# A change to a kernel

A Trainium2 kernel in raw Bass. Each change is traced through the code before it is run; then its result is given, and at the end why.

## The inputs

From the reference program:

~~~python
D_MODEL = 1024
BATCH = 1
SEQ = 512
DEPTH = 1
GRID_W = 64
CTX_LEN = 256
N_ADA = 6
DIFF_HEADS = 8
DIFF_DH = 64
Q_W = 2 * DIFF_HEADS * DIFF_DH
K_W = 2 * DIFF_HEADS * DIFF_DH
V_W = DIFF_HEADS * 2 * DIFF_DH
ATTN_OUT = V_W
Q_BLK = 128
ROPE_BASE = 10000.0
SGU_CHUNK = 128
SGU_GROUPS = 8
SGU_W = 1024
SGU_GROUP_W = SGU_W // SGU_GROUPS
Z_W = 2 * SGU_W
GATE_W = 2 * D_MODEL
IN_W = Q_W + K_W + V_W + Z_W + GATE_W
PEER_HEADS = 8
PEER_N_KEYS = 128
PEER_N_EXPERTS = PEER_N_KEYS * PEER_N_KEYS
PEER_TOPK = 16
PEER_PK_DIM = 128
PEER_Q_DIM = 2 * PEER_PK_DIM
PEER_BLK = 128
RMS_EPS = 1e-6
DEPTH_2 = 2
N_MIXERS = 2
RWKV_HEAD = 64
RWKV_HEADS = D_MODEL // RWKV_HEAD
DECAY_LORA = 64
AAA_LORA = 64
MV_LORA = 32
GATE_LORA = 160
GN_EPS = 64e-5
N_RWKV_BRANCHES = 6
ATT_HEADS = 16
QK_HEAD = 64
V_HEAD = 64
Q_LORA = 256
KV_LORA = 128
IDX_HEADS = 8
IDX_DIM = 64
TOPK_MAX = 256
Q_BLOCK = 128
DSA_IN = Q_LORA + KV_LORA + IDX_DIM + IDX_HEADS
REL_BUCKETS = 32
REL_MAX_DIST = 128
def setup_inputs(seed=0):
    out = dict(first_inputs(seed))
    for name, value in second_inputs(seed + 1).items():
        if name != "x":
            out[name + "_2"] = value
    return out
def setup_inputs(seed=0):
    import zlib
    import numpy as np
    out = dict(_drawn_inputs(seed))
    spreads = {}
    factors = {'g_pre_mix': 4.968,
     'g_post_mix': 6.045,
     'g_post_ffn': 8.0,
     'b_gate': 8.0,
     'lambda_q1': 4.087,
     'lambda_q2': 8.0,
     'lambda_k2': 3.921,
     'subln_g': 7.364,
     'sgu_ln_g': 7.849,
     'sgu_ln_b': 7.892,
     'sgu_b': 7.763,
     'rwkv_w1_2': 5.348,
     'rwkv_w2_2': 5.242,
     'rwkv_a0_2': 5.475,
     'rwkv_k_k_2': 8.0,
     'rwkv_k_a_2': 5.014,
     'rwkv_lnx_g_2': 8.0,
     'rwkv_lnx_b_2': 8.0,
     'dsa_q_norm_g_2': 8.0,
     'dsa_kv_norm_g_2': 8.0,
     'dsa_kidx_g_2': 8.0,
     'dsa_kidx_b_2': 8.0,
     'ffn_conv_b_2': 5.959}
    for name, (base, spread) in spreads.items():
        noise = np.random.default_rng([zlib.crc32(name.encode()), seed]).standard_normal(out[name].shape)
        drawn = base * np.exp(spread * noise) if base else spread * noise
        out[name] = __import__('jax').numpy.asarray(drawn.astype(out[name].dtype))
    for name, factor in factors.items():
        out[name] = (out[name] * factor).astype(out[name].dtype)
    return out
~~~

## The kernel

This version passes the check below. Parts that the changes do not touch are left out, as marked.

~~~python
from contextlib import ExitStack, contextmanager
import numpy as np
import concourse.bass as bass
from concourse import mybir
F32 = mybir.dt.float32
F32R = mybir.dt.float32r
U32 = mybir.dt.uint32
ALU = mybir.AluOpType
ACT = mybir.ActivationFunctionType
AX = mybir.AxisListType
P = 128
D = 1024
T = 512
CTX = 256
KD = D // P
TT = T // P
W = 512
HEADS = 16
DH = 64
LK = T + CTX
# ... lines 21 to 34 left out
        first = min([SEM_BASE, *(sem.num for sem in also)])
        nc.all_engine_barrier(sems_to_clear=range(first, SEM_BASE + len(names)))
def gather_semaphores(nc, ctx, table, slots):
    first = GATHER_BASE[table]
    return [ctx.enter_context(nc.semaphore(f"{table}{n}_rows_loaded", num=first + n)) for n in range(slots)]
class Steps:
    def __init__(self, eng, sem):
        self.eng, self.sem, self.n = eng, sem, 0
    def __call__(self, ins, wait=True):
        ins.then_inc(self.sem, 1)
# ... lines 45 to 49 left out
def tensors(nc, ctx):
    def sb(name, shape, dt=F32):
        return ctx.enter_context(nc.sbuf_tensor(name, shape, dt, allow_name_mangling=True))
    def ps(name, shape, dt=F32):
        return ctx.enter_context(nc.psum_tensor(name, shape, dt, allow_name_mangling=True))
    return sb, ps
def root_reciprocal(pool, steps, out, src, eps, mhalf):
    steps(pool.tensor_scalar(out, src, eps, None, ALU.add))
    return pool.tensor_tensor(out, out, mhalf, ALU.pow)
def over_partitions(row):
    return row.to_broadcast([P, row.shape[1]])
# ... lines 61 to 67 left out
def split_pair(nc, ctx, name, tokens=T):
    sb, _ = tensors(nc, ctx)
    return tuple(sb(f"{name}_{part}", [P, KD, tokens], F32R) for part in ("hi", "lo"))
def split_lo(dve, split, i, acc, hi_done, copied):
    cols = slice(i * P, (i + 1) * P)
    dve.wait_ge(hi_done, i + 1)
    dve.tensor_tensor(split[1][:, :, cols], acc[:, i % 2], split[0][:, :, cols].bitcast(F32), ALU.subtract).then_inc(copied, 1)
def diff_attention(nc, d, split, kept, kept_loaded):
    VH = 8
# ... lines 77 to 88 stand in the diff
        q, k, ident = kept
        keys_kept, queries_kept = kept_loaded
        hold = sb("at_hold", [P, (TT + KT) * D + P])
        v = sb("at_v", [P, KT, D])
        qT = sb("at_qT", [P, KD, T])
# ... lines 94 to 111 stand in the diff
                return q[:, i], qT[:, :, i * P:(i + 1) * P]
# ... lines 113 to 132 stand in the diff
                for n, (what, i) in enumerate(order):
                    if (what, i) == ("q", 0):
                        pe.wait_ge(queries_kept, 16)
                    if n >= 2:
# ... lines 137 to 192 stand in the diff
                    act.activation(tile_of(what, i)[1], turned_out(n), ACT.Copy,
# ... lines 194 to 221 stand in the diff
                for n in range(1, len(order), 2):
                    what, i = order[n]
                    dve.wait_ge(turned, n + 1)
                    if what == "q":
# ... lines 226 to 232 stand in the diff
                step.wait()
                dve.sem_inc(lam_summed, 1)
# ... lines 235 to 241 stand in the diff
                    step(dve.scalar_tensor_tensor(rs[:, 1, m:m + 1], rs[:, 1, m:m + 1], lam[:, 5:6], st[:, m, 2:3],
                                                  ALU.mult, ALU.mult))
                    if m >= 2:
# ... lines 245 to 281 stand in the diff
    U, V, GA, GS, Y = 3 * D, 4 * D, 5 * D, 6 * D, 0
    first_col = [V, V + W, U, U + W, D, D + W, 2 * D, 2 * D + W, 0, W, GA, GA + W, GS, GS + W, Y, Y + W]
    KV, Q = (4, 5, 6, 7), (8, 9)
    tiles = [6 if b in KV else 4 for b in range(NB)]
    before = [sum(tiles[:b]) for b in range(NB + 1)]
    bank_at = [before[b] + (2 + G if b > 4 else 0) + (2 * TT if b > Q[-1] else 0) for b in range(NB)]
    SUM = bank_at[4] + tiles[4]
    MIX, TURN = SUM + 2, bank_at[Q[-1]] + tiles[Q[-1]]
# ... lines 290 to 292 left out
    with phase(nc, "r0_loaded", "r1_loaded", "r2_loaded", "r3_loaded", "r4_loaded", "r5_loaded", "r6_loaded", "r7_loaded",
               "s0_stored", "s1_stored", "s2_stored", "s3_stored", "s4_stored", "s5_stored", "s6_stored", "s7_stored",
               "small_loaded", "w_hi", "w_lo", "slice_used", "unit_done", "gelu_done", "averaged", "rooted", "v_done", "mixed",
               "gated", "turned", "hi_done", "lo_done", "copied", "ga_done", "gs_done", "rotated", "c_loaded", "silu_done",
               "x0_loaded", "x1_loaded", "x2_loaded", "x3_loaded", "x4_loaded", "x5_loaded",
               "a0_loaded", "a1_loaded", "a2_loaded", "a3_loaded", "a0_begun", "a1_begun", "a2_begun", "a3_begun", "squared", "row_rooted", "row_scaled", "row_turned", "row_out",
               "silu_room", "fold_done", "mod_summed", "mod_out", "mod_turned", "mod_added", "h_hi", "h_full", "h_lo",
               "m0_loaded", "m1_loaded", "m2_loaded", "m3_loaded", "added_up", "late_summed", "late_row", "late_stored",
               "pool_steps", "dve_steps") as (
            r0_loaded, r1_loaded, r2_loaded, r3_loaded, r4_loaded, r5_loaded, r6_loaded, r7_loaded,
            s0_stored, s1_stored, s2_stored, s3_stored, s4_stored, s5_stored, s6_stored, s7_stored,
            small_loaded, w_hi, w_lo, slice_used, unit_done, gelu_done, averaged, rooted, v_done, mixed,
            gated, turned, hi_done, lo_done, copied, ga_done, gs_done, rotated, c_loaded, silu_done,
            x0_loaded, x1_loaded, x2_loaded, x3_loaded, x4_loaded, x5_loaded,
            a0_loaded, a1_loaded, a2_loaded, a3_loaded, a0_begun, a1_begun, a2_begun, a3_begun, squared, row_rooted, row_scaled, row_turned, row_out,
            silu_room, fold_done, mod_summed, mod_out, mod_turned, mod_added, h_hi, h_full, h_lo,
            m0_loaded, m1_loaded, m2_loaded, m3_loaded, added_up, late_summed, late_row, late_stored,
            pool_steps, dve_steps), ExitStack() as ctx:
        sb, ps = tensors(nc, ctx)
# ... lines 312 to 314 left out
        with ExitStack() as own:
            early, _ = tensors(nc, own)
            total = early("ip_late", [P, 4, D])
            piece = early("ip_piece", [P, 4, D])
        s = split_pair(nc, ctx, "ip_s")
        with ExitStack() as own:
            early, _ = tensors(nc, own)
            rows = early("ip_rows", [P, XT, D])
            xT = early("ip_xT", [P, KD, LK])
        h = split_pair(nc, ctx, "ip_h", LK)
# ... lines 325 to 337 left out
        st = sb("ip_st", [P, TT, 2, 6])
        mv = sb("ip_mv", [P, TT, 2])
        rs = sb("ip_rs", [P, TT])
        mhalf = sb("ip_mhalf", [P, 1])
        ident = sb("ip_ident", [P, P])
# ... lines 343 to 352 left out
        ss = sb("ip_ss", [P, XT])
# ... lines 354 to 358 left out
        junk = stage[:, 0:2].rearrange("p a w -> p (a w)")
        gs = z[:, :, D:2 * D]
# ... lines 361 to 374 left out
        def free(eng, m):
# ... lines 376 to 382 left out
            elif TURN <= m < TURN + 2 * TT:
                eng.wait_ge(lo_done, (m - TURN) // 2 + 1)
# ... lines 385 to 395 left out
        def row_turn(i):
            return acc[:, i % 2 * 2:i % 2 * 2 + 2, :].rearrange("p b w -> p (b w)").rearrange("p (k t) -> p k t", k=KD)
# ... lines 398 to 400 left out
        with nc.Block() as block:
# ... lines 402 to 557 left out
            def _(act):
# ... lines 559 to 563 left out
                def scale_rows(n):
                    i = row_order[n]
                    act.wait_ge(row_rooted, n + 1)
                    act.activation(rows[:, i], rows[:, i], ACT.Copy, scale=rstd[:, i:i + 1]).then_inc(row_scaled, 1)
                def split_h(u, k):
                    act.activation(h[0][:, k, side(u)], xT[:, k, side(u)], ACT.Identity, bias=vec[:, k, u:u + 1],
                                   scale=gain[:, k, u:u + 1]).then_inc(h_hi, 1)
# ... lines 571 to 623 left out
            def _(pool):
                steps = Steps(pool, pool_steps)
                steps(pool.memset(mhalf[:], -0.5))
                steps(pool.memset(xhalf[:], -0.5))
                for n, i in enumerate(row_order):
                    pool.wait_ge(squared, n + 1)
                    root_reciprocal(pool, steps, rstd[:, i:i + 1], ss[:, i:i + 1], 1e-6, xhalf[:, i:i + 1]).then_inc(row_rooted, 1)
                for n in range(NB * KD):
                    pool.wait_ge(w_hi, n + 1)
                    pool.tensor_tensor(wl[:, n % RING], raw[:, n % RING], wh[:, n % RING].bitcast(F32),
                                       ALU.subtract).then_inc(w_lo, 1)
                    if n == 5 * KD - 1:
                        for i in range(TT):
                            pool.wait_ge(averaged, i + 1)
                            root_reciprocal(pool, steps, rs[:, i:i + 1], mv[:, i, 1:2], 1e-5, mhalf[:]).then_inc(rooted, 1)
            @block.vector
            def _(dve):
# ... lines 641 to 672 left out
                def add_mod(first, last):
                    dve.wait_ge(mod_turned, last // 4)
# ... lines 675 to 680 left out
                    dve.wait_ge(mod_added, last // 4 - 2)
                def lower_h(u, k):
# ... lines 683 to 686 left out
                    dve.tensor_tensor(h[1][:, k, side(u)], at, h[0][:, k, side(u)].bitcast(F32), ALU.subtract).then_inc(h_lo, 1)
                dve.wait_ge(c_loaded, 64)
                dve.tensor_tensor(fold, ident[:, 0:P // 2], ident[:, P // 2:P], ALU.add).then_inc(fold_done, 1)
                for m in range(AB):
                    dve.wait_ge(mod_summed, m + 1)
                    dve.tensor_copy(modr[:, m], acc[:, 4 + m % 2, :]).then_inc(mod_out, 1)
                    if m < 3:
                        for n in (2 * m, 2 * m + 1):
                            i = row_order[n]
                            dve.wait_ge(row_turned, n + 1)
                            dve.tensor_copy(xT[:, :, i * P:(i + 1) * P], row_turn(n)).then_inc(row_out, 1)
# ... lines 698 to 708 left out
                for j in range(4 * KD):
                    k, q = divmod(j, 4)
                    dve.wait_ge(m_loaded[j % 4], 16 * (j // 4 + 1))
                    if k == 0:
                        dve.tensor_scalar(total[:, q], piece[:, j % 4], cs[:, k, 0:1], None, ALU.mult).then_inc(added_up, 1)
                    else:
                        dve.wait_ge(added_up, j - 3)
                        dve.scalar_tensor_tensor(total[:, q], piece[:, j % 4], cs[:, k, 0:1], total[:, q], ALU.mult,
                                                 ALU.add).then_inc(added_up, 1)
                dve.wait_ge(small_loaded, 112)
                for i in range(TT):
                    v = z[:, i, D:2 * D]
                    dve.wait_ge(gelu_done, TT + i + 1)
                    for half in range(2):
                        step(dve.bn_stats(st[:, i, half, :], v[:, half * W:(half + 1) * W]), wait=False)
                    step.wait()
                    dve.bn_aggr(mv[:, i, :], st[:, i].rearrange("p s c -> p (s c)")).then_inc(averaged, 1)
                for i in range(TT):
                    v = z[:, i, D:2 * D]
                    dve.wait_ge(averaged, i + 1)
                    step(dve.scalar_tensor_tensor(v, v, mv[:, i, 0:1], gv[:], ALU.subtract, ALU.mult))
                    dve.wait_ge(rooted, i + 1)
                    dve.scalar_tensor_tensor(v, v, rs[:, i:i + 1], bv[:], ALU.mult, ALU.add).then_inc(v_done, 1)
# ... lines 732 to 744 left out
                for i in range(TT):
                    at = slice(i * P, (i + 1) * P)
                    dve.wait_ge(hi_done, i + 1)
                    dve.tensor_tensor(s[1][:, :, at], turn(i), s[0][:, :, at].bitcast(F32), ALU.subtract).then_inc(lo_done, 1)
                for b in (10, 11, 12, 13):
                    for t in range(TT):
                        dve.wait_ge(unit_done, before[b] + t + 1)
                        out = place(b, t) if b < 12 else gs[:, t, cols(b)]
                        at = (b - 10) * W
                        dve.tensor_tensor(out, bank(bank_at[b] + t), bg[:, at:at + W], ALU.add).then_inc(copied, 1)
                for b in (14, 15):
                    for t in range(TT):
                        dve.wait_ge(unit_done, before[b] + t + 1)
                        dve.wait_ge(gs_done, (b - 14) * TT + t + 1)
                        dve.tensor_tensor(place(b, t), bank(bank_at[b] + t), gs[:, t, cols(b)], ALU.mult).then_inc(copied, 1)
def mix_and_query(nc, d, x, keys_in, keys_loaded):
    CR, QB = 16, 4
    with phase(nc, "a0_loaded", "a1_loaded", "a2_loaded", "a3_loaded", "o0_loaded", "o1_loaded", "c0_loaded", "c1_loaded", "c2_loaded",
# ... lines 763 to 774 stand in the diff
        rows = sb("mq_rows", [P, 2, D])
        gt = sb("mq_gt", [P, D])
        gain = sb("mq_gain", [P, D])
        shift = sb("mq_shift", [P, D])
        junk = sb("mq_junk", [P, D])
        st = sb("mq_st", [P, TT, 4])
        mhalf = sb("mq_mhalf", [P, 1])
# ... lines 782 to 788 stand in the diff
            al = sb("mq_al", [P, KD, D], F32R)
        with ExitStack() as own:
            sb, _ = tensors(nc, own)
            ch = sb("mq_ch", [P, CR, W], F32R)
            cl = sb("mq_cl", [P, CR, W], F32R)
            araw = sb("mq_araw", [P, 4, D])
# ... lines 795 to 799 left out
        acc = ps("mq_acc", [P, 8, W])
# ... lines 801 to 823 left out
        def vec(at):
            return over_partitions(d["mod"][:, at * D:(at + 1) * D])
        with nc.Block() as block:
            @block.sync
            def _(sp):
                def load_a(k):
                    if k >= 4:
                        sp.wait_ge(a_lo, k - 3)
                    sp.dma_start(araw[:, k % 4], wa[:, k]).then_inc(a_loaded[k % 4], 16)
# ... lines 833 to 849 left out
                    sp.wait_ge(x_done, i + 1)
                    sp.dma_start(d["x1"][tok(i), :], xs[i][:]).then_inc(x_stored[i], 16)
                def store_q(n):
# ... lines 853 to 858 stand in the diff
                load_x(0)
                for k in range(4, KD):
                    load_a(k)
# ... lines 862 to 880 left out
                sp.dma_start(d["xm"], rows[:, 0]).then_inc(row_kept, 16)
# ... lines 882 to 898 left out
                for n in range(7, QB * TT):
                    store_q(n)
                    if n == 10:
                        sp.wait_ge(o_done, TT)
# ... lines 903 to 907 left out
                sp.wait_ge(row_kept, 16)
# ... lines 909 to 911 left out
            def _(pe):
# ... lines 913 to 919 left out
                def branch(i):
                    for k in range(KD):
                        wide(A[i], i, k, ah, al, a_done)
# ... lines 923 to 927 left out
                def turn_rows(n, j):
                    pe.wait_ge(rows_ready, j + 1)
                    for k in range(KD):
                        mm = pe.transpose(turn(n)[:, k, :], rows[:, j % 2, k * P:(k + 1) * P], ident[:])
# ... lines 932 to 943 left out
                for k in range(KD):
                    pe.wait_ge(a_lo, k + 1)
                    wide(A[0], 0, k, ah, al, a_done)
                    wide(A[1], 1, k, ah, al, a_done)
# ... lines 948 to 992 left out
                            pe.wait_ge(out_ready, TT + t + 1)
                        query(b, t)
            @block.scalar
# ... lines 996 to 1002 stand in the diff
                def c_split(n):
                    act.wait_ge(c_loaded[n % 4], 16 * (n // 4 + 1))
                    if n < CR:
# ... lines 1006 to 1016 left out
                def square_y(i):
                    act.wait_ge(o_done, i + 1)
                    if i:
                        act.wait_ge(summed, 2 * i)
                    act.activation(halves(junk[:]), pair(O[i]), ACT.Square, scale=D ** -0.5,
                                   accum_out=st[:, i, 0:1]).then_inc(summed, 1)
                def square_x(i):
                    act.wait_ge(x_done, i + 1)
                    act.wait_ge(summed, 2 * i + 1)
                    act.activation(junk[:], xs[i][:], ACT.Square, scale=D ** -0.5, accum_out=st[:, i, 2:3]).then_inc(summed, 1)
# ... lines 1027 to 1034 left out
                    act.activation(stage[:, n % 4], query_bank(b, t), ACT.Copy).then_inc(out_ready, 1)
                act.dma_start(ident[:], d["ident"]).then_inc(vec_loaded, 16)
                act.dma_start(gt[:], vec(2)).then_inc(vec_loaded, 16)
                act.dma_start(rows[:, 0], over_partitions(d["g_post_mix"])).then_inc(vec_loaded, 16)
# ... lines 1039 to 1044 stand in the diff
                for k in range(KD):
                    o_split(k)
                copy_hi(T1[0], 0, 0)
                copy_hi(T1[1], 1, 1)
# ... lines 1049 to 1081 left out
            def _(pool):
                steps = Steps(pool, pool_steps)
                roots = 0
                def o_rest(k):
                    pool.wait_ge(o_hi, k + 1)
                    pool.tensor_tensor(ol[:, k], raw[:, k % 2], oh[:, k].bitcast(F32), ALU.subtract).then_inc(o_lo, 1)
                def c_rest(n):
                    pool.wait_ge(c_hi, n + 1)
                    pool.tensor_tensor(cl[:, n % CR], craw[:, n % 4], ch[:, n % CR].bitcast(F32), ALU.subtract).then_inc(c_lo, 1)
                def root(i, at):
# ... lines 1092 to 1094 left out
                    root_reciprocal(pool, steps, st[:, i, at + 1:at + 2], st[:, i, at:at + 1], 1e-6, mhalf[:]).then_inc(rooted, 1)
                steps(pool.memset(mhalf[:], -0.5))
# ... lines 1097 to 1117 left out
            def _(dve):
                step = Steps(dve, dve_steps)
                def combine(i):
                    c = rows[:, i % 2]
                    dve.wait_ge(a_done, i + 1)
                    dve.wait_ge(gates_loaded, 32 * (i + 1))
                    if i >= 2:
                        dve.wait_ge(turned, i - 1)
                    step(dve.tensor_tensor(halves(c), pair(A[i]), halves(gates[:, 0]), ALU.mult))
                    dve.tensor_tensor(c, c, gates[:, 1], ALU.add).then_inc(rows_ready, 1)
                    dve.wait_ge(rows_ready, i + 1)
                    dve.sem_inc(combined, 1)
                def copy_lo(n, i, j):
                    dve.wait_ge(hi_done, j + 1)
                    dve.tensor_tensor(xl[:, :, tok(i)], turn(n), xh[:, :, tok(i)].bitcast(F32), ALU.subtract).then_inc(lo_done, 1)
                def join(i):
                    r = rows[:, i % 2]
                    dve.wait_ge(rooted, 2 * i + 1)
                    dve.wait_ge(turned, TT + i - 1)
                    if i == 2:
                        dve.wait_ge(row_kept, 16)
                    dve.scalar_tensor_tensor(halves(r), pair(O[i]), st[:, i, 1:2], halves(gt[:]), ALU.mult,
                                             ALU.mult).then_inc(y_read, 1)
                    dve.wait_ge(y_read, i + 1)
                    dve.wait_ge(x_loaded[i], 16 * (1 + i // 3))
                    dve.tensor_tensor(xs[i][:], xs[i][:], r, ALU.add).then_inc(x_done, 1)
                    dve.wait_ge(x_done, i + 1)
# ... lines 1145 to 1153 stand in the diff
                combine(0)
                combine(1)
                combine(2)
                copy_lo(T1[0], 0, 0)
                copy_lo(T1[1], 1, 1)
                combine(3)
# ... lines 1160 to 1171 left out
NK = 128
HK = PH * TK
SEG = 2 * PH
LOW = -3.0e38
RB = 32
ND = T - P
# ... lines 1178 to 1188 left out
    sb, _ = tensors(nc, ctx)
# ... lines 1190 to 1196 left out
def expert_scores(nc, d, x, ut, ut_loaded, total, picked, weight, n_loaded, keyed, first):
# ... lines 1198 to 1209 left out
    with phase(nc, "u0_loaded", "u1_loaded", "u2_loaded", "u3_loaded", "u_hi", "u_lo", "h_done", "gelu_done",
               "h0_stored", "h1_stored", "h2_stored", "h3_stored",
               "row0_loaded", "row1_loaded", "row2_loaded", "row3_loaded", "small_loaded", "squared", "rooted",
               "turned", "turn_copied", "scores_done", "scores_copied", "searched", "maxed",
               "exp_done", "sel_ready", "sel_turned", "sel_copied", "pool_steps", "dve_steps",
# ... lines 1215 to 1222 left out
        sb, ps = tensors(nc, ctx)
        xh, xl = x
        hb = ps("ex_hb", [P, 2, T])
        with ExitStack() as own:
            sb, ps = tensors(nc, own)
            q = sb("ec_q", [P, 2, SEG, NK])
            junk = sb("ec_junk", [P, 2, NK])
            ss = sb("ec_ss", [P, TT, SEG])
            mhalf = sb("ec_mhalf", [P, SEG])
            keys = sb("ec_keys", [P, 2, NK])
            qT = sb("ec_qT", [P, SEG, P])
# ... lines 1234 to 1248 left out
            sc = ps("ec_sc", [P, SEG, NK])
        with ExitStack() as own:
            sb, ps = tensors(nc, own)
# ... lines 1252 to 1255 left out
        sb, ps = tensors(nc, ctx)
# ... lines 1257 to 1262 left out
        ident = sb("ec_ident", [P, P])
        iota = sb("ec_iota", [P, NK])
        row = sb("ex_row", [P, D])
        more = sb("ex_near", [P, NR - TT, D])
# ... lines 1267 to 1274 left out
        with nc.Block() as block:
# ... lines 1276 to 1281 left out
                def step(at, n):
                    sp.wait_ge(u_lo, at + 1)
                    load_u(at + SLOTS, n % SLOTS)
                    store(at - LATE, n - LATE)
# ... lines 1286 to 1381 left out
            def _(act):
# ... lines 1383 to 1392 left out
                def square(i):
                    act.wait_ge(loaded[i], 16)
                    for g in range(SEG):
                        if i * SEG + g >= 2:
                            act.wait_ge(squared, i * SEG + g - 1)
                        act.activation(junk[:, g % 2, :], q[:, i % 2, g, :], ACT.Square, scale=NK ** -0.5,
                                       accum_out=ss[:, i, g:g + 1]).then_inc(squared, 1)
# ... lines 1400 to 1493 left out
            def _(pool):
                steps = Steps(pool, pool_steps)
# ... lines 1496 to 1664 left out
def expert_sums(nc, d, total, picked, weight, n_loaded, keyed, ready, next_in, next_loaded, rows_stored):
    BODY = 2 * GI
    RING = 4
    HALVES = D // W
    OB = (TT - 1) * HALVES
    with phase(nc, "e0_loaded", "e1_loaded", "v0_loaded", "v1_loaded", "v_hi", "v_lo", "gated", "act_hi", "act_lo", "key_done",
# ... lines 1671 to 1675 left out
        sb, ps = tensors(nc, ctx)
# ... lines 1677 to 1681 left out
        ah = sb("es_ah", [P, RING, ND], F32R)
        al = sb("es_al", [P, RING, ND], F32R)
# ... lines 1684 to 1686 left out
        ident = sb("jn_ident", [P, P])
        junk = sb("jn_junk", [P, 2, D])
        st = sb("jn_st", [P, TT, 2])
        mhalf = sb("jn_mhalf", [P, 1])
# ... lines 1691 to 1702 left out
        e_loaded, v_loaded = (e0_loaded, e1_loaded), (v0_loaded, v1_loaded)
        with nc.Block() as block:
# ... lines 1705 to 1771 left out
            def _(act):
# ... lines 1773 to 1785 left out
                def square(i):
                    if i:
                        act.wait_ge(out_done, i)
                    else:
                        act.wait_ge(summed, NK + 1)
                    if i >= 2:
                        act.wait_ge(squared, i - 1)
                    act.activation(junk[:, i % 2], y_row(i), ACT.Square, scale=D ** -0.5, accum_out=st[:, i, 0:1]).then_inc(squared, 1)
# ... lines 1794 to 1806 left out
            def _(pool):
                steps = Steps(pool, pool_steps)
# ... lines 1809 to 1859 left out
        sb, _ = tensors(nc, own)
# ... lines 1861 to 1871 left out
def projected_ffn(nc, d, x, w, n, x_in, x_out, first, onward=None, onward_loaded=None, bias_stored=None):
# ... lines 1873 to 1877 left out
    RING = 4
# ... lines 1879 to 1882 left out
    with phase(nc, "p0_loaded", "p1_loaded", "p2_loaded", "p3_loaded", "p_hi", "p_lo", "rows_loaded", "vec_loaded", "tile_done",
# ... lines 1884 to 1893 left out
        sb, ps = tensors(nc, ctx)
# ... lines 1895 to 1898 left out
        ident = sb("pf_ident", [P, P])
        st = sb("pf_st", [P, 2, TT, 2, 6])
        mv = sb("pf_mv", [P, 2, TT, 2])
        rs = sb("pf_rs", [P, 2, TT])
        mhalf = sb("pf_mhalf", [P, 2])
# ... lines 1904 to 1906 left out
        shim = sb("pf_shim", [P, 72])
# ... lines 1908 to 1915 left out
        if onward:
            lat, kiT, wi, vec, weights = onward
            rb, hot, fb = raw[0:32, 0, 0, 0:AH], raw[0:32, 0, 1, 0:BIAS], raw[0:AH, 1, 0, 0:BIAS]
            with ExitStack() as own:
# ... lines 1920 to 1922 left out
                junk = sb("pf_junk", [P, QL])
# ... lines 1924 to 1953 left out
        with nc.Block() as block:
# ... lines 1955 to 2107 left out
            def _(act):
                def split(count, u):
# ... lines 2110 to 2125 left out
                with act.Fori(0, C // 2) as i:
                    for u in range(2):
                        act.wait_ge(h_done, i * 2 + u + 1)
                        for s in range(2):
                            act.wait_ge(up_done, i * 4 + 2 * u + s + 1)
                            ch = bass.ds(i * 2 + (u + s * C), 1)
                            act.activation(cv[:, u, s, :], up[:, u, s, :], ACT.Identity, bias=cb[:, ch],
                                           scale=cw[:, ch, 2]).then_inc(base_done, 1)
# ... lines 2134 to 2169 left out
            def _(pool):
                steps = Steps(pool, pool_steps)
                def split(b, u):
# ... lines 2173 to 2280 left out
NC_ = T // RC
LOG_DECAY = -float(np.exp(-0.5))
def rwkv_inputs(nc, d, given, low_loaded, rows_stored, carried, gates, stored, slot_loaded, masks_loaded):
# ... lines 2284 to 2290 left out
    with phase(nc, "small_loaded", "ones_loaded", "w0_loaded", "w1_loaded", "w_hi", "w_lo", "mixed", "x_hi", "x_lo", "low_done", "low_ready",
# ... lines 2292 to 2296 left out
        sb, ps = tensors(nc, ctx)
# ... lines 2298 to 2324 left out
        kk, kn, first, c, cp, rc, nrm = (work[:, n, :] for n in range(10, 17))
        sq, b = t1, t2
        acc = ps("ri_acc", [P, 6, T])
        two = ps("ri_two", [P, 2, T])
# ... lines 2329 to 2564 left out
                    def step(ins, wait=True):
                        nonlocal steps
                        ins.then_inc(dve_steps, 1)
                        steps += 1
                        if wait:
                            dve.wait_ge(dve_steps, base + steps)
# ... lines 2571 to 2632 left out
        sb, ps = tensors(nc, ctx)
        bonus, gate, norm = gates
        _, ar01, bk01, vT01, mask2, lmask, emask, eye, ident, _, _ = carried
# ... lines 2636 to 2677 left out
        split = [(c, e, c ^ turn) for turn in range(2) for e in range(NC_) for c in range(2)]
# ... lines 2679 to 3017 left out
        sb, ps = tensors(nc, ctx)
# ... lines 3019 to 3175 left out
        sb, _ = tensors(nc, ctx)
# ... lines 3177 to 3180 left out
AH = 16
IH = 8
QL, KL = 256, 128
# ... lines 3184 to 3191 left out
        sb, ps = tensors(nc, ctx)
# ... lines 3193 to 3228 left out
    N = AH * TT
    SL = 4
    TURN, PV = 3, 4
    ROUNDS = CHOSEN // 8
    tiles = range(1, TT)
# ... lines 3234 to 3244 left out
        sb, ps = tensors(nc, ctx)
        r = sb("ck_r", [P, 2, T])
        sc = sb("ck_sc", [P, TT, T])
        top = sb("ck_top", [P, 2, 8])
        tb = sb("sa_tb", [P, AH, T])
        ident = sb("sa_ident", [P, P])
# ... lines 3251 to 3254 left out
        st = sb("sa_st", [P, N, 2])
        rs = sb("sa_rs", [P, N])
        rows = sb("sa_rows", [P, TT, D])
# ... lines 3258 to 3365 left out
                def logits(n):
                    dve.wait_ge(s_done, n + 1)
                    dve.wait_ge(bias_ready, n + 1)
                    if n >= SL:
                        dve.wait_ge(exp_done, n - SL + 1)
                    dve.tensor_tensor_reduce(lg[:, n % SL, 0:width(n)], sp_[:, n % 4, 0:width(n)], bm[:, n % 2, 0:width(n)], 1.0,
                                             3.0e38, ALU.add, ALU.min, st[:, n, 0:1]).then_inc(logits_done, 1)
# ... lines 3373 to 3424 left out
        sb, _ = tensors(nc, ctx)
        o = {"qT": sb("so_qT", [P, KD, T]), "kT": sb("so_kT", [P, KD, T]), "v": sb("so_v", [P, TT, D]),
             "qiT": sb("so_qiT", [P, IH // 2, T]), "kiT": sb("so_kiT", [P, T]), "wi": sb("so_wi", [P, TT, IH]),
             "am": sb("so_am", [P, TT, T])}
# ... lines 3429 to 3450 left out
        sb, _ = tensors(nc, ctx)
# ... lines 3452 to 3454 left out
        first = [ctx.enter_context(nc.semaphore(f"first_{n}_loaded", num=FIRST_BASE + i)) for i, n in enumerate(("gates", "values"))]
# ... lines 3456 to 3462 left out
        sb, _ = tensors(nc, own)
# ... lines 3464 to 3493 left out
        first = first_slices(nc, late, "fo", FIRST_SPLIT)
# ... lines 3495 to 3498 left out
        first = first_slices(nc, late, "fs", 0)
# ... lines 3500 to 3510 left out
    c = {"ident": np.eye(P, dtype=f), "iota": np.tile(np.arange(P, dtype=f), (P, 1))}
# ... lines 3512 to 3580 left out
~~~

## The check

Each version is built for the chip and then run in the instruction-level simulator with its race detector on. The run must end, and the outputs must be finite and agree with the reference within bounds. A version can fail by a data race, a semaphore race, a deadlock, NaN or inf, wrong values, a read of memory that it has not written, or a refusal by the build. The simulator fills memory that was never written with NaN and refuses most reads of bytes that still belong to an earlier tile. The race detector takes semaphore waits and drains, with what follows from them, as order. Queue order serves between TensorE's matmuls and transposes, except in the row-tile case below; on another engine it does not order a compute instruction's write after an earlier compute instruction's read, whatever the distance. It also counts as data races, when nothing orders them, two engines on one PSUM bank and 32-partition quadrant, reads included; two matmuls from different row tiles of one tiling mode into one bank and quadrant; and two Pool instructions in which different Q7 cores both read or both write the same 16 partitions, the cores being counted from each operand's start partition. A wait on an engine's compute instruction covers its earlier compute instructions. Most reads of SBUF or PSUM bytes last written under another tensor's name are refused, padding included.

## Change 1, to the kernel above

~~~diff
--- before.py
+++ after.py
@@ -77,12 +77,14 @@
     KT = LK // P
     SCALE = DH ** -0.5
     N = VH * TT
+    TURN, PV, SQUARE = 2, 3, 4
+    PIECES = ((0, W, LK), (1, LK - W, LK), (0, 0, W), (1, 0, LK - W))
     with phase(nc, "small_loaded", "turned", "turn_copied",
-               "lam_summed", "lam_exp", "turn_out", "v_loaded", "scores_done", "max_done", "exp_done",
+               "lam_summed", "lam_exp", "turn_out", "v_loaded", "scores_done", "min_done", "exp_done",
                "probs_done", "probs_turned", "probs_copied", "o_done", "o_copied", "squared", "rooted", "rows_done",
                "o_turned", "o_hi", "o_out", "pool_steps", "dve_steps") as (
             small_loaded, turned, turn_copied, lam_summed, lam_exp,
-            turn_out, v_loaded, scores_done, max_done, exp_done, probs_done, probs_turned, probs_copied,
+            turn_out, v_loaded, scores_done, min_done, exp_done, probs_done, probs_turned, probs_copied,
             o_done, o_copied, squared, rooted, rows_done, o_turned, o_hi, o_out, pool_steps,
             dve_steps), ExitStack() as ctx:
         sb, ps = tensors(nc, ctx)
@@ -94,18 +96,18 @@
         kT = sb("at_kT", [P, KD, LK])
         lam4 = sb("at_lam4", [P, 4, DH])
         lam = sb("at_lam", [P, 8])
-        gs = sb("at_gs", [P, P])
         tmp = sb("at_tmp", [P, 2, DH])
         e = sb("at_e", [P, 2, 2, LK])
         a = sb("at_a", [P, 2, LK])
         aT = sb("at_aT", [P, 2, LK])
         st = sb("at_st", [P, N, 4])
         rs = sb("at_rs", [P, 2, N])
-        mhalf = sb("at_mhalf", [P, VH])
+        mhalf = sb("at_mhalf", [P, TT])
         o = sb("at_o", [P, TT, D])
-        ss = sb("at_ss", [P, TT, VH])
-        sc = ps("at_sc", [P, 2, 1024])
-        tr = [ps("at_tr", [P, 1024]), ps("at_ops", [P, 1024])]
+        junk = sb("at_junk", [P, P])
+        ss = sb("at_ss", [P, VH, TT])
+        sc = ps("at_sc", [P, 2, 2 * LK])
+        tr = ps("at_tr", [P, D])
         order = [("c", 0), ("c", 1), ("k", 0), ("k", 1), ("k", 2), ("k", 3), ("q", 0), ("q", 1), ("q", 2), ("q", 3)]
         def tile_of(what, i):
             if what == "q":
@@ -113,20 +115,24 @@
             j = i if what == "c" else 2 + i
             return k[:, j], kT[:, :, j * P:(j + 1) * P]
         def turned_out(n):
-            return tr[n % 2][:].rearrange("p (k t) -> p k t", k=KD)
+            return (tr[:], sc[:, 0, 0:D])[n % 2].rearrange("p (k t) -> p k t", k=KD)
+        def row_turn(i):
+            return (tr[:], sc[:, 0, 0:D], sc[:, 1, 0:D])[i % 3].rearrange("p (k t) -> p k t", k=KD)
+        def logits(n):
+            return sc[:, n % 2].rearrange("p (c k) -> p c k", c=2)
+        out = tr[:, LK:LK + P]
         with nc.Block() as block:
             @block.sync
             def _(sp):
                 sp.dma_start(lam4[:], d["lambda4"].to_broadcast([P, 4 * DH])).then_inc(small_loaded, 16)
-                sp.dma_start(gs[:], over_partitions(d["subln_g"])).then_inc(small_loaded, 16)
                 sp.dma_start(v[:], d["kv"].rearrange("(t p) n -> p t n", p=P)[:, :, D:2 * D]).then_inc(v_loaded, 16)
             @block.gpsimd
             def _(pool):
                 steps = Steps(pool, pool_steps)
                 steps(pool.memset(mhalf[:], -0.5))
-                for i in range(TT):
-                    pool.wait_ge(squared, N - TT + i + 1)
-                    root_reciprocal(pool, steps, ss[:, i], ss[:, i], 1e-6, mhalf[:]).then_inc(rooted, 1)
+                for h in range(VH):
+                    pool.wait_ge(squared, TT * (h + 1))
+                    root_reciprocal(pool, steps, ss[:, h], ss[:, h], 1e-6, mhalf[:]).then_inc(rooted, 1)
             @block.tensor
             def _(pe):
                 pe.wait_ge(keys_kept, 32)
@@ -137,56 +143,52 @@
                         pe.wait_ge((turn_copied, turn_out)[n % 2], n // 2)
                     rows = tile_of(what, i)[0]
                     for c in range(KD):
-                        mm = pe.transpose(tr[n % 2][:, c * P:(c + 1) * P], rows[:, c * P:(c + 1) * P], ident[:])
+                        mm = pe.transpose(turned_out(n)[:, c, :], rows[:, c * P:(c + 1) * P], ident[:])
                     mm.then_inc(turned, 1)
                 pe.wait_ge(turn_copied, len(order) // 2)
                 pe.wait_ge(turn_out, len(order) // 2)
-                for n in range(N + 3):
+                for n in range(N + PV):
                     if n < N:
                         h, i = divmod(n, TT)
-                        for c in range(2):
-                            if n:
-                                pe.wait_ge(exp_done, 2 * (n - 1) + c + 1)
+                        if n >= 2:
+                            pe.wait_ge(exp_done, 2 * (n - 1))
+                        for c, first, last in PIECES:
                             rows = slice(DH * c, DH * c + DH)
-                            lhs = qT[rows, h, i * P:(i + 1) * P]
-                            pe.matmul(sc[:, c, 0:W], lhs, kT[rows, h, 0:W], start=True, stop=True)
-                            pe.matmul(sc[:, c, W:LK], lhs, kT[rows, h, W:LK], start=True,
-                                      stop=True).then_inc(scores_done, 1)
-                    if 2 <= n <= N + 1:
-                        m = n - 2
-                        pe.wait_ge(probs_done, m + 1)
-                        if m:
-                            pe.wait_ge(probs_copied, m)
-                        for c in range(KT):
-                            mm = pe.transpose(tr[0][:, c * P:(c + 1) * P], a[:, m % 2, c * P:(c + 1) * P], ident[:])
-                        mm.then_inc(probs_turned, 1)
-                    if n == 3:
+                            mm = pe.matmul(logits(n)[:, c, first:last], qT[rows, h, i * P:(i + 1) * P], kT[rows, h, first:last],
+                                           start=True, stop=True)
+                        mm.then_inc(scores_done, 1)
+                    if n == PV:
                         pe.wait_ge(v_loaded, 16)
-                    if n >= 3:
-                        m = n - 3
+                    if n >= PV:
+                        m = n - PV
                         h = m // TT
                         pe.wait_ge(probs_copied, m + 1)
-                        if m >= 2:
-                            pe.wait_ge(o_copied, m - 1)
                         for c in range(KT):
-                            mm = pe.matmul(tr[1][:, (m % 2) * W:(m % 2) * W + P], aT[:, m % 2, c * P:(c + 1) * P],
-                                           v[:, c, h * P:(h + 1) * P], start=(c == 0), stop=(c == KT - 1))
+                            mm = pe.matmul(out, aT[:, m % 2, c * P:(c + 1) * P], v[:, c, h * P:(h + 1) * P], start=(c == 0),
+                                           stop=(c == KT - 1))
                         mm.then_inc(o_done, 1)
+                    if TURN <= n < N + TURN:
+                        m = n - TURN
+                        pe.wait_ge(probs_done, m + 1)
+                        for c in range(KT):
+                            if c == W // P and m:
+                                pe.wait_ge(o_copied, m)
+                            mm = pe.transpose(tr[:, c * P:(c + 1) * P], a[:, m % 2, c * P:(c + 1) * P], ident[:])
+                        mm.then_inc(probs_turned, 1)
                 pe.wait_ge(o_copied, N)
+                pe.wait_ge(rows_done, VH)
                 for i in range(TT):
-                    pe.wait_ge(rows_done, i + 1)
-                    if i >= 2:
-                        pe.wait_ge(o_out, i - 1)
+                    if i >= 3:
+                        pe.wait_ge(o_out, i - 2)
                     for c in range(KD):
-                        mm = pe.transpose(tr[i % 2][:, c * P:(c + 1) * P], o[:, i, c * P:(c + 1) * P], ident[:])
+                        mm = pe.transpose(row_turn(i)[:, c, :], o[:, i, c * P:(c + 1) * P], ident[:])
                     mm.then_inc(o_turned, 1)
             @block.scalar
             def _(act):
-                def square(m):
+                def copy_o(m):
                     h, i = divmod(m, TT)
-                    act.wait_ge(o_copied, m + 1)
-                    act.activation(q[:, i, h * P:(h + 1) * P], o[:, i, h * P:(h + 1) * P], ACT.Square, scale=P ** -0.5,
-                                   accum_out=ss[:, i, h:h + 1]).then_inc(squared, 1)
+                    act.wait_ge(o_done, m + 1)
+                    act.activation(o[:, i, h * P:(h + 1) * P], out, ACT.Copy, scale=rs[:, 0, m:m + 1]).then_inc(o_copied, 1)
                 for n in range(0, len(order), 2):
                     what, i = order[n]
                     act.wait_ge(turned, n + 1)
@@ -194,28 +196,26 @@
                                    scale=-SCALE if what == "q" else 1.0).then_inc(turn_copied, 1)
                 act.wait_ge(lam_summed, 1)
                 act.activation(lam[:, 2:4], lam[:, 0:2], ACT.Exp).then_inc(lam_exp, 1)
-                for n in range(N + 2):
-                    if n < N:
-                        if n >= 2:
-                            act.wait_ge(probs_done, n - 1)
-                        for c in range(2):
-                            act.wait_ge(max_done, 2 * n + c + 1)
-                            act.activation(e[:, n % 2, c], sc[:, c, 0:LK], ACT.Exp, bias=st[:, n, c:c + 1], scale=-1.0,
-                                           accum_out=st[:, n, 2 + c:3 + c]).then_inc(exp_done, 1)
-                    if n >= 2:
-                        m = n - 2
+                for n in range(N + PV):
+                    if n >= PV:
+                        m = n - PV
                         act.wait_ge(probs_turned, m + 1)
                         if m >= 2:
                             act.wait_ge(o_done, m - 1)
-                        act.activation(aT[:, m % 2], tr[0][:, 0:LK], ACT.Copy).then_inc(probs_copied, 1)
-                    if n >= 6:
-                        square(n - 6)
-                for m in range(N - 4, N):
-                    square(m)
+                        act.activation(aT[:, m % 2], tr[:, 0:LK], ACT.Copy).then_inc(probs_copied, 1)
+                    if 1 <= n <= N:
+                        m = n - 1
+                        act.wait_ge(min_done, m + 1)
+                        if m >= 2:
+                            act.wait_ge(probs_done, m - 1)
+                        for c in range(2):
+                            act.activation(e[:, m % 2, c], logits(m)[:, c, :], ACT.Exp, bias=st[:, m, c:c + 1], scale=-1.0,
+                                           accum_out=st[:, m, 2 + c:3 + c]).then_inc(exp_done, 1)
+                    if n >= PV:
+                        copy_o(n - PV)
                 for i in range(TT):
                     act.wait_ge(o_turned, i + 1)
-                    act.activation(split[0][:, :, i * P:(i + 1) * P], tr[i % 2][:].rearrange("p (k t) -> p k t", k=KD),
-                                   ACT.Copy).then_inc(o_hi, 1)
+                    act.activation(split[0][:, :, i * P:(i + 1) * P], row_turn(i), ACT.Copy).then_inc(o_hi, 1)
             @block.vector
             def _(dve):
                 step = Steps(dve, dve_steps)
@@ -226,7 +226,7 @@
                         dve.tensor_scalar(tile_of(what, i)[1], turned_out(n), -SCALE, None, ALU.mult).then_inc(turn_out, 1)
                     else:
                         dve.tensor_copy(tile_of(what, i)[1], turned_out(n)).then_inc(turn_out, 1)
-                dve.wait_ge(small_loaded, 32)
+                dve.wait_ge(small_loaded, 16)
                 for c in range(2):
                     step(dve.tensor_tensor_reduce(tmp[:, c], lam4[:, 2 * c], lam4[:, 2 * c + 1], 1.0, 0.0,
                                                   ALU.mult, ALU.add, lam[:, c:c + 1]), wait=False)
@@ -235,7 +235,6 @@
                 dve.wait_ge(lam_exp, 1)
                 step(dve.tensor_tensor(lam[:, 4:5], lam[:, 3:4], lam[:, 2:3], ALU.subtract))
                 step(dve.tensor_scalar(lam[:, 5:6], lam[:, 4:5], -0.2, None, ALU.add))
-                step(dve.tensor_scalar(gs[:], gs[:], 0.8, None, ALU.mult))
                 def combine(m):
                     dve.wait_ge(exp_done, 2 * m + 2)
                     step(dve.reciprocal(rs[:, :, m], st[:, m, 2:4]))
@@ -245,37 +244,40 @@
                         dve.wait_ge(probs_turned, m - 1)
                     dve.scalar_tensor_tensor(a[:, m % 2], e[:, m % 2, 1], rs[:, 1, m:m + 1], e[:, m % 2, 0], ALU.mult,
                                              ALU.add).then_inc(probs_done, 1)
-                def copy_o(m):
+                def square(m):
                     h, i = divmod(m, TT)
-                    dve.wait_ge(o_done, m + 1)
-                    dve.tensor_scalar(o[:, i, h * P:(h + 1) * P], tr[1][:, (m % 2) * W:(m % 2) * W + P],
-                                      rs[:, 0, m:m + 1], None, ALU.mult).then_inc(o_copied, 1)
+                    rows = o[:, i, h * P:(h + 1) * P]
+                    dve.wait_ge(o_copied, m + 1)
+                    if m:
+                        dve.wait_ge(squared, m)
+                    dve.tensor_tensor_reduce(junk[:], rows, rows, 1.0 / P, 0.0, ALU.mult, ALU.add,
+                                             ss[:, h, i:i + 1]).then_inc(squared, 1)
+                def scale_rows(h):
+                    rows = o[:, :, h * P:(h + 1) * P]
+                    dve.wait_ge(rooted, h + 1)
+                    dve.scalar_tensor_tensor(rows, rows, 0.8, ss[:, h].unsqueeze(2).to_broadcast([P, TT, P]), ALU.mult,
+                                             ALU.mult).then_inc(rows_done, 1)
+                scaled = 0
                 for n in range(N):
-                    for c in range(2):
-                        dve.wait_ge(scores_done, 2 * n + c + 1)
-                        dve.tensor_reduce(st[:, n, c:c + 1], sc[:, c, 0:LK], AX.X, ALU.min).then_inc(max_done, 1)
+                    dve.wait_ge(scores_done, n + 1)
+                    dve.tensor_reduce(st[:, n, 0:2], logits(n), AX.X, ALU.min).then_inc(min_done, 1)
                     if n:
                         combine(n - 1)
-                    if n >= 4:
-                        copy_o(n - 4)
-                def rest(i):
+                    if n >= SQUARE:
+                        square(n - SQUARE)
+                    if n >= SQUARE + TT + 2 and (n - SQUARE - 2) % TT == 0:
+                        scale_rows(scaled)
+                        scaled += 1
+                combine(N - 1)
+                for m in range(N - SQUARE, N):
+                    square(m)
+                for h in range(scaled, VH):
+                    scale_rows(h)
+                for i in range(TT):
                     at = slice(i * P, (i + 1) * P)
                     dve.wait_ge(o_hi, i + 1)
-                    dve.tensor_tensor(split[1][:, :, at], tr[i % 2][:].rearrange("p (k t) -> p k t", k=KD),
-                                      split[0][:, :, at].bitcast(F32), ALU.subtract).then_inc(o_out, 1)
-                combine(N - 1)
-                for m in range(N - 4, N):
-                    copy_o(m)
-                dve.wait_ge(o_copied, N)
-                for i in range(TT):
-                    dve.wait_ge(rooted, i + 1)
-                    for h in range(VH):
-                        rows = o[:, i, h * P:(h + 1) * P]
-                        ins = dve.scalar_tensor_tensor(rows, rows, ss[:, i, h:h + 1], gs[:], ALU.mult, ALU.mult)
-                    ins.then_inc(rows_done, 1)
-                    if i:
-                        rest(i - 1)
-                rest(TT - 1)
+                    dve.tensor_tensor(split[1][:, :, at], row_turn(i), split[0][:, :, at].bitcast(F32),
+                                      ALU.subtract).then_inc(o_out, 1)
 def input_products(nc, d, kept, kept_loaded):
     RING, NB, G = 8, 16, 8
     XT, AB, LP = LK // P, 4, 4
@@ -763,12 +765,12 @@
                "c3_loaded", "a_hi", "a_lo", "o_hi", "o_lo", "c_hi", "c_lo", "gates_loaded", "x0_loaded", "x1_loaded", "x2_loaded",
                "vec_loaded", "a_done", "o_done", "c_used", "c_done", "combined", "rows_ready", "turned", "hi_done", "lo_done",
                "summed", "rooted", "y_read", "x_done", "x0_stored", "x1_stored", "x2_stored", "x3_stored", "out_ready", "q0_stored", "q1_stored", "q2_stored", "q3_stored",
-               "row_kept", "pool_steps", "dve_steps") as (
+               "row_kept", "sub_loaded", "pool_steps", "dve_steps") as (
             a0_loaded, a1_loaded, a2_loaded, a3_loaded, o0_loaded, o1_loaded, c0_loaded, c1_loaded, c2_loaded,
             c3_loaded, a_hi, a_lo, o_hi, o_lo, c_hi, c_lo, gates_loaded, x0_loaded, x1_loaded, x2_loaded,
             vec_loaded, a_done, o_done, c_used, c_done, combined, rows_ready, turned, hi_done, lo_done,
             summed, rooted, y_read, x_done, x0_stored, x1_stored, x2_stored, x3_stored, out_ready, q0_stored, q1_stored, q2_stored, q3_stored,
-            row_kept, pool_steps, dve_steps), ExitStack() as ctx:
+            row_kept, sub_loaded, pool_steps, dve_steps), ExitStack() as ctx:
         sb, ps = tensors(nc, ctx)
         xh, xl = x
         xr = sb("mq_x", [P, D])
@@ -782,7 +784,8 @@
         ident = sb("mq_ident", [P, P])
         gates = sb("mq_gates", [P, 2, D])
         raw = sb("mq_raw", [P, 2, D])
-        shim = sb("mq_shim", [P, 104])
+        shim = sb("mq_shim", [P, 102])
+        sub = sb("mq_sub", [P, 2])
         with ExitStack() as own:
             sb, _ = tensors(nc, own)
             ah = sb("mq_ah", [P, KD, D], F32R)
@@ -853,6 +856,7 @@
                     b, t = divmod(n, TT)
                     sp.wait_ge(out_ready, n + 1)
                     sp.dma_start(d["qp"][tok(t), b * W:(b + 1) * W], stage[:, n % 4]).then_inc(q_stored[n % 4], 16)
+                sp.dma_start(sub[:, 0:1], d["subln_g"].rearrange("o p -> p o")).then_inc(sub_loaded, 16)
                 for k in range(4):
                     load_a(k)
                 load_gates(0)
@@ -996,7 +1000,7 @@
             def _(act):
                 def a_split(k):
                     act.wait_ge(a_loaded[k % 4], 16 * (k // 4 + 1))
-                    act.activation(ah[:, k], araw[:, k % 4], ACT.Copy).then_inc(a_hi, 1)
+                    act.activation(ah[:, k], araw[:, k % 4], ACT.Copy, scale=sub[:, 0:1]).then_inc(a_hi, 1)
                 def o_split(k):
                     act.wait_ge(o_loaded[k % 2], 16 * (k // 2 + 1))
                     act.activation(oh[:, k], raw[:, k % 2], ACT.Copy).then_inc(o_hi, 1)
@@ -1039,6 +1043,7 @@
                 act.dma_start(rows[:, 1], over_partitions(d["g_pre_ffn"])).then_inc(vec_loaded, 16)
                 act.dma_start(shift[:], vec(3)).then_inc(vec_loaded, 16)
                 act.dma_start(gain[:], vec(4)).then_inc(vec_loaded, 16)
+                act.wait_ge(sub_loaded, 16)
                 for k in range(KD):
                     a_split(k)
                 act.wait_ge(a_lo, KD)
@@ -1145,9 +1150,11 @@
                     dve.wait_ge(rooted, 2 * i + 2)
                     step(dve.scalar_tensor_tensor(r, xs[i][:], st[:, i, 3:4], gain[:], ALU.mult, ALU.mult))
                     dve.tensor_tensor(r, r, shift[:], ALU.add).then_inc(rows_ready, 1)
+                dve.wait_ge(sub_loaded, 16)
                 for k in range(KD):
                     dve.wait_ge(a_hi, k + 1)
-                    dve.tensor_tensor(al[:, k], araw[:, k % 4], ah[:, k].bitcast(F32), ALU.subtract).then_inc(a_lo, 1)
+                    dve.scalar_tensor_tensor(al[:, k], araw[:, k % 4], sub[:, 0:1], ah[:, k].bitcast(F32), ALU.mult,
+                                             ALU.subtract).then_inc(a_lo, 1)
                 dve.wait_ge(vec_loaded, 96)
                 step(dve.tensor_tensor(gt[:], gt[:], rows[:, 0], ALU.mult), wait=False)
                 step(dve.scalar_tensor_tensor(gain[:], gain[:], 1.0, rows[:, 1], ALU.add, ALU.mult))
~~~

### Trace

1. The hunks in order.
- Constants: `TURN, PV, SQUARE = 2, 3, 4` and `PIECES` are new, and `max_done` becomes `min_done`.
- Buffers: `gs` goes and `junk` [P,128] comes. `mhalf` becomes [P,4] and `ss` [P,8,4]. PSUM `sc` becomes [P,2,1536] and `tr` a single [P,1024].
- Views: `turned_out`, `row_turn`, `logits` and `out = tr[:, 768:896]`.
- Sync drops the `subln_g` load. Pool roots per head.
- PE: two score buffers, four pieces per unit, PV before the transposes, row turns over three places.
- ACT: copies `aT`, runs the exps one unit later, and now copies `o`.
- DVE: one min per unit, `square`, and `scale_rows` by 0.8. The final waits change.
- `mix_and_query`: new `sub` and `sub_loaded`, shim 104 to 102. The A weights are scaled by `sub` in the hi and lo splits.

2. PSUM layout. `sc` takes 2·1536·4 = 12288 bytes, six banks. `tr` takes 4096 bytes, two banks. The total is 16 KiB, so it fits exactly. Half 0 of `sc` is banks 0-2, half 1 is banks 3-5, and `tr` is banks 6-7 if the tensors are laid in order. Each half is 6144 bytes, so its halves start on bank boundaries.

3. Does each score piece stay in one bank? `logits(n)[:, c, first:last]` puts component c at column 768c of the half.
- Piece (0,512,768): columns 512-767, second bank.
- Piece (1,256,768): columns 1024-1535, third bank.
- Piece (0,0,512): columns 0-511, first bank.
- Piece (1,0,256): columns 768-1023, second bank.
No piece crosses a bank and none exceeds 512 columns. Each is a single matmul with `start=True`, so clearing bits in the second bank loses no partial sum: the data stays. The values close.

4. Which row tiles write those banks? `rows = slice(DH * c, DH * c + DH)` gives partitions 0-63 for c=0 and 64-127 for c=1. Both `qT[rows, ...]` and `kT[rows, ...]` start there, so c=0 runs in the row tile at 0 and c=1 in the row tile at 64, both with K=64 and 128 output partitions, one tiling mode. The second bank receives piece 1 from row tile 0 and piece 4 from row tile 64, over the same four quadrants. In the old layout component 0 had banks 0-1 of `sc` and component 1 banks 2-3, so no bank was shared.

5. Does anything order piece 1 before piece 4? For n=0 no wait is issued in the block. For n=2 the only wait is `pe.wait_ge(exp_done, 2 * (n - 1))`, with value 2, ahead of all four pieces. For n=31 the wait is for 60, again ahead. Within the loop over `PIECES` no wait and no drain stands; only the last `mm` increments `scores_done`. Pieces 2 and 3 lie between: piece 2 shares row tile 64 with piece 4, piece 3 shares row tile 0 with piece 1. Queue order gives 1 before 3 and 2 before 4, but no edge from row tile 0 to row tile 64. The Trainium skill's PSUM page says that two TensorE writes from different row tiles of one tiling mode into one bank and quadrant raise a collision, and leaves synchronisation to software. The distance of two matmuls is not a stated order. The suspicion does not close: the pair at n=0 is an unordered bank conflict.

6. Reuse of a half across units. Piece 1 of n=2 follows the exp of unit 0, and that exp waited for `scores_done` through `min_done`, so it follows piece 4 of unit 0. This closes across units. Exp against the min on one bank: `act.wait_ge(min_done, m + 1)` orders ACT after DVE.

7. `tr` in the steady loop. At n=10 the PE runs PV m=7 after `probs_copied` 8, so ACT has finished reading `tr[:, 0:768]`. The transposes for m=8 write columns 0-511 of bank 6, then wait `o_copied` 8 before columns 512-767 of bank 7, where `out` lies. That is the copy of unit 7. ACT's next read of `tr` waits `probs_turned`. `aT` slot reuse is guarded by `o_done` m-1. This closes.

8. Deadlock? At ACT trip 10: copy `aT` 7 needs PE transposes of trip 9, exp 9 needs scores 9, and `copy_o(7)` needs PV of PE trip 10. PE trip 10 first needs `exp_done` 18, exp of unit 8, made at ACT trip 9, then `probs_copied` 8, made at the start of ACT trip 10. Its transposes of unit 8 need `probs_done` 9 from DVE trip 9, and `o_copied` 8 from the end of ACT trip 10. DVE trip 10 squares unit 6, copied at ACT trip 9. No cycle appears.

9. The tail. ACT reads `rs[:, 0, m]` after `o_done`, which followed `probs_done` m+1; the reciprocal comes before that on DVE and is awaited by `step`. `scale_rows(0)` runs at n=10, with squares 0-6 issued; Pool needs `squared` 4. The last call inside the loop is n=30, head 5; heads 6 and 7 follow after all 32 squares. `rows_done` reaches 8, as PE waits. `junk` is serialised by `squared` m. `row_turn(3)` reuses `tr` after `o_out` 1. `mhalf` [P,4] matches `ss[:, h]`.

10. `sub`. The DMA fills `sub[:, 0:1]` before ACT's and DVE's wait for 16. Row k·128+p of A meets `subln_g[p]`, since every head is 128 wide, and 0.8 is applied in `scale_rows`. The lo part is araw·sub minus ah, consistent with the hi part. The shim loses two columns and `sub` takes two. Values close, and the single-element runs of the DMA are slow but legal.

11. Weighing. The printed lines close the values, the slots and the waits everywhere but in `PIECES`. There the c=0 and c=1 matmuls share the middle bank of each half from two row tiles without a semaphore between them, on every unit from n=0. The order of `PIECES` keeps the pair apart in the queue, but queue order does not serve across row tiles. The forecast is a data race reported on that PSUM bank, at the first score unit.

Verdict before the run: it fails with a data race (chance of passing: 17 in 100).

### Result

The version failed with a data race.

~~~text
PsumBankConflict: PSUM bank conflict (core 0): PE WRITE(at_sc_4047) and the earlier PE WRITE(at_sc_4047) both use PSUM bank 1, partitions 0-31, and nothing orders them: the earlier instruction is PE instruction #1953 and engine PE is only synchronized with PE instructions through #1952. PSUM collision: two Tensor Engine matmuls from different row tiles (stationary operands at SBUF partitions 0 and 64, tiling mode 64x128) write the same PSUM bank quadrant (partitions 0-127 and 0-127) without ordering. The PE array runs different row tiles of one tiling mode concurrently; on trn2 this is NRT error 1004 (PSUM_COLLISION) at 4 or more fp32 columns per matmul and silently wrong sums at 1-2 columns.
Prior Instruction I-4184 :  PE Matmult wait:S[turn_out]>=5 out=[dt.float32@at_sc_4047_set+512:[[3072, 128], [1, 256]]] in=[dt.float32@at_kT_4034_set+512:[[6144, 64], [1, 256]], dt.float32@at_qT_4033_set:[[4096, 64], [1, 128]]] start_tensor_calc=True stop_tensor_calc=True tile_size=(64, 128) tile_position=(0, 0) 
Current Instruction I-4187 :  PE Matmult out=[dt.float32@at_sc_4047_set+768:[[3072, 128], [1, 256]]] in=[dt.float32@at_kT_4034_set+393216:[[6144, 64], [1, 256]], dt.float32@at_qT_4033_set+262144:[[4096, 64], [1, 128]]] start_tensor_calc=True stop_tensor_calc=True tile_size=(64, 128) tile_position=(64, 0)  update:S[scores_done]++1
~~~

## Trying a fix

Steps 4 and 5 found it: #1953 is the piece `(0, W, LK)` at +512 from row tile 0, and I-4187 is `(1, 0, LK - W)` at +768 from row tile 64, both in bank 1. PE is synchronized only through #1952. The repair needs a wait on the first piece before the fourth.

~~~diff
--- before.py
+++ after.py
@@ -153,9 +153,12 @@
                         if n >= 2:
                             pe.wait_ge(exp_done, 2 * (n - 1))
-                        for c, first, last in PIECES:
+                        for piece, (c, first, last) in enumerate(PIECES):
+                            if piece == 3:
+                                pe.wait_ge(scores_done, 2 * n + 1)
                             rows = slice(DH * c, DH * c + DH)
                             mm = pe.matmul(logits(n)[:, c, first:last], qT[rows, h, i * P:(i + 1) * P], kT[rows, h, first:last],
                                            start=True, stop=True)
-                        mm.then_inc(scores_done, 1)
+                            if piece in (0, 3):
+                                mm.then_inc(scores_done, 1)
                     if n == PV:
                         pe.wait_ge(v_loaded, 16)
@@ -260,5 +263,5 @@
                 scaled = 0
                 for n in range(N):
-                    dve.wait_ge(scores_done, n + 1)
+                    dve.wait_ge(scores_done, 2 * n + 2)
                     dve.tensor_reduce(st[:, n, 0:2], logits(n), AX.X, ALU.min).then_inc(min_done, 1)
                     if n:
~~~

The first piece of unit n brings `scores_done` to 2n + 1 and the fourth to 2n + 2, so the PE wait orders the shared bank and DVE still waits for the whole unit. The other two pieces have banks of their own, and the next unit uses the other half. The self-wait counts an instruction already issued, so it cannot deadlock. The count reaches 64. What remains is a fault in the `sub` path or the tail that this one hid. Chance of passing: 85 in 100.

The patched version passed the check.

The run confirms that the wait for `2 * n + 1` closes the conflict in the simulator; the patched version was not run on a chip. It cures the fault, since the fourth matmul waits for the first one's completion. It gives up any overlap between those two and keeps the four pieces and the packed layout. The fault that the try named as remaining, in the `sub` path or the tail, did not appear: the patched version passed with both in place. No run tested either alone. No other printed place needs the same mend.

## Why change 1 failed

The deciding rule is in the check and in the PSUM page of the Trainium skill: matmuls from different row tiles of one tiling mode need ordering into one bank and quadrant, and queue order does not give it. Before the change each component owned two banks of `sc`, so no bank received both row tiles.

Harm on a chip is unclear. Overlap gives error 1004 at these widths, but two 512-column matmuls lie between, one on each row tile, and the TensorE page reports matmuls starting and ending in program order. That may keep this pair apart by timing; not run.

The trace in hindsight. Steps 3 to 5 decided it. The message also settles, for the shared bank, the layout that step 2 left conditional. Recounting the waits 2 and 60, `exp_done` 18, and the heads scaled in the loop (n = 10 to 30, heads 0-5) gives the same values. Step 10 rested on left-out lines: the view `wa` that maps A's rows to `subln_g[p]` is not printed. The patched version keeps the rest of the change, so in the simulator its values, slots and waits hold.

To carry over. When a PSUM layout is packed more tightly, list for each bank the start partition of the operands of every matmul that writes it. Writes from two row tiles of one tiling mode into one bank and quadrant need an order from a semaphore wait or a drain, even with other matmuls in between.
